# A change to a kernel

A Trainium2 kernel in Tile. Each change is traced through the code before it is run; then its result is given, and at the end why.

## The inputs

From the reference program:

~~~python
D_MODEL = 2048
BATCH = 1
SEQ = 1024
DEPTH = 1
DEC_BATCH = 8
DEC_SEQ = 16
PAST_LEN = 1024
CHUNK = 64
Q_BLOCK = 128
D_MIX = D_MODEL
D_POOL = D_MIX // 2
POOL_WINDOWS = (2, 4, 8, 16)
N_POOL_GROUPS = len(POOL_WINDOWS)
POOL_GROUP = D_POOL // N_POOL_GROUPS
POOL_HIST = max(POOL_WINDOWS) - 1
N_HEADS = 8
D_NOPE = 128
D_ROPE = 64
D_V = 128
D_MLA = N_HEADS * D_V
Q_RANK = D_MODEL // 4
KV_RANK = D_MODEL // 8
D_PLE = 256
ROPE_THETA = 10000.0
EPS = 1e-6
ATTN_SCALE = (D_NOPE + D_ROPE) ** -0.5
NEG_INF = -1e30
D_IN = 2 * D_POOL + Q_RANK + KV_RANK + D_ROPE + D_MLA
SPLIT_IDX = (D_POOL, 2 * D_POOL, 2 * D_POOL + Q_RANK, 2 * D_POOL + Q_RANK + KV_RANK,
             2 * D_POOL + Q_RANK + KV_RANK + D_ROPE)
kernel_name = 'hymba_pool_mla_streaming_step'
_drawn_inputs = setup_inputs
def setup_inputs(seed: int = 0) -> dict:
    key = jax.random.key(seed)
    ks = jax.random.split(key, 32)
    f32 = jnp.float32
    def nrm(k, shape, scale=1.0):
        return jax.random.normal(k, shape, f32) * scale
    def gain(k, n):
        return 1.0 + 0.1 * jax.random.normal(k, (DEPTH, n), f32)
    return {
        'x_prompt': nrm(ks[0], (BATCH, SEQ, D_MODEL)),
        'x_sample': nrm(ks[1], (DEC_BATCH, DEC_SEQ, D_MODEL)),
        'cache_ckv': nrm(ks[2], (DEPTH, DEC_BATCH, PAST_LEN, KV_RANK)),
        'cache_krope': nrm(ks[3], (DEPTH, DEC_BATCH, PAST_LEN, D_ROPE)),
        'state_pool': nrm(ks[4], (DEPTH, DEC_BATCH, POOL_HIST, D_POOL)),
        'p_prompt': nrm(ks[5], (DEPTH, BATCH, SEQ, D_PLE)),
        'p_sample': nrm(ks[6], (DEPTH, DEC_BATCH, DEC_SEQ, D_PLE)),
        'norm_g': gain(ks[7], D_MODEL),
        'w_in': nrm(ks[8], (DEPTH, D_MODEL, D_IN), D_MODEL ** -0.5),
        'q_norm_g': gain(ks[9], Q_RANK),
        'w_uq': nrm(ks[10], (DEPTH, Q_RANK, N_HEADS * (D_NOPE + D_ROPE)), Q_RANK ** -0.5),
        'kv_norm_g': gain(ks[11], KV_RANK),
        'w_ukv': nrm(ks[12], (DEPTH, KV_RANK, N_HEADS * (D_NOPE + D_V)), KV_RANK ** -0.5),
        'q_nope_g': gain(ks[13], D_NOPE),
        'q_rope_g': gain(ks[14], D_ROPE),
        'k_nope_g': gain(ks[15], D_NOPE),
        'k_rope_g': gain(ks[16], D_ROPE),
        'w_pool': nrm(ks[17], (DEPTH, N_POOL_GROUPS, POOL_GROUP, POOL_GROUP), POOL_GROUP ** -0.5),
        'pool_scale': gain(ks[18], D_POOL),
        'w_out': nrm(ks[19], (DEPTH, D_MIX, D_MODEL), D_MIX ** -0.5),
        'ple_norm_g': gain(ks[20], D_MODEL),
        'w_ple_gate': nrm(ks[21], (DEPTH, D_MODEL, D_MODEL), D_MODEL ** -0.5),
        'b_ple_gate': nrm(ks[22], (DEPTH, D_MODEL), 0.01),
        'w_ple': nrm(ks[23], (DEPTH, D_PLE, D_MODEL), D_PLE ** -0.5),
    }
def setup_inputs(seed=0):
    import zlib
    import numpy as np
    out = dict(_drawn_inputs(seed))
    spreads = {}
    factors = {'cache_ckv': 3.057,
     'cache_krope': 5.722,
     'q_norm_g': 8.0,
     'q_nope_g': 8.0,
     'q_rope_g': 8.0,
     'k_nope_g': 8.0,
     'ple_norm_g': 3.262,
     'b_ple_gate': 53.412}
    for name, (base, spread) in spreads.items():
        noise = np.random.default_rng([zlib.crc32(name.encode()), seed]).standard_normal(out[name].shape)
        drawn = base * np.exp(spread * noise) if base else spread * noise
        out[name] = __import__('jax').numpy.asarray(drawn.astype(out[name].dtype))
    for name, factor in factors.items():
        out[name] = (out[name] * factor).astype(out[name].dtype)
    return out
~~~

## The kernel

This version passes the check below. Parts that the changes do not touch are left out, as marked.

~~~python
from contextlib import ExitStack
import concourse.bass as bass
from concourse import mybir
F32 = mybir.dt.float32
F32R = mybir.dt.float32r
I32 = mybir.dt.int32
AF = mybir.ActivationFunctionType
ALU = mybir.AluOpType
AX = mybir.AxisListType
PSUM = bass.MemoryType.PSUM
DRAM = bass.MemoryType.DRAM
D = 2048
# ... lines 13 to 15 left out
NTOK = SEQ + NB * NS
P = 128
KT = D // P
TB = 384
NT = NTOK // TB
HIST = 15
H = 8
DN = 128
DR = 64
QR = 512
KVR = 256
# ... lines 27 to 31 left out
GAINS = (("norm_g", KT), ("ple_norm_g", KT), ("q_norm_g", 4), ("kv_norm_g", 2), ("b_ple_gate", KT), ("pool_scale", 8),
         ("q_nope_g", 1), ("k_nope_g", 1))
class K:
    def __init__(self, tc, io):
        self.tc, self.nc, self.io = tc, tc.nc, io
        self.n = 0
        self.queue = []
    def later(self, gen):
        if next(gen, self) is not self:
            self.queue.append(gen)
    def tick(self):
        self.queue = [g for g in self.queue if next(g, self) is not self]
    def name(self, s):
        self.n += 1
        return f"{s}_{self.n}"
    def t(self, pool, shape, tag, dt=F32, **kw):
        return pool.tile(shape, dt, tag=tag, name=self.name(tag), **kw)
    def split(self, hi, lo, src, scale=None, eng=None):
        nc = self.nc
        eng = eng or nc.vector
        if scale is None:
            nc.scalar.activation(hi, src, AF.Copy)
            eng.tensor_tensor(lo, src, hi, ALU.subtract)
        else:
            nc.scalar.activation(hi, src, AF.Copy, scale=scale)
            eng.scalar_tensor_tensor(lo, src, scale, hi, ALU.mult, ALU.subtract)
    def mm3(self, out, sh, sl, mh, ml, start, stop):
# ... lines 59 to 61 left out
        self.last = mm(out, sh, ml, start=False, stop=stop)
    def rsqrt(self, pool, y, v, tag):
# ... lines 64 to 66 left out
        ve.tensor_scalar(y.bitcast(I32), v.bitcast(I32), -0.5, RSQRT_SEED, ALU.mult, ALU.add)
        for _ in range(3):
            ve.tensor_tensor(a[:], y, y, ALU.mult)
            ve.scalar_tensor_tensor(a[:], a[:], -0.5, v, ALU.mult, ALU.mult)
            ve.scalar_tensor_tensor(y, a[:], 1.5, y, ALU.add, ALU.mult)
    def spread(self, pool, ps, out, r):
        nc = self.nc
        n = r.shape[1]
        rb = self.t(pool, [P, n, P], "sq")
# ... lines 76 to 78 left out
        nc.scalar.activation(out[:], ps[:, :n * P], AF.Copy)
def load_w(k, wp, src, chunks=range(KT // WKC), scales=None, bufs=5):
    nc = k.nc
    out = {}
    for c in chunks:
        raw = k.t(wp, [P, WKC, P], "wraw", bufs=3)
        nc.sync.dma_start(raw[:], src[:, c * WKC:(c + 1) * WKC, :])
        hi = k.t(wp, [P, WKC, P], "wh", F32R, bufs=bufs)
        lo = k.t(wp, [P, WKC, P], "wl", F32R, bufs=bufs)
        if scales is None:
            k.split(hi[:], lo[:], raw[:])
        else:
            for j in range(WKC):
                kt = c * WKC + j
                k.split(hi[:, j, :], lo[:, j, :], raw[:, j, :], scales[:, kt:kt + 1])
        out[c] = (hi, lo)
    return out
def project(k, ps, w, xh, xl, kts=range(KT)):
# ... lines 97 to 100 left out
class Quick:
    def __init__(self, k, wp, tp, ep, bank):
        self.k, self.wp, self.tp, self.ep, self.bank = k, wp, tp, ep, bank
        self.tail = lambda: None
    def raw(self, src, c):
        raw = self.k.t(self.wp, [P, 8, P], "wraw", bufs=3)
        self.k.nc.sync.dma_start(raw[:], src[:, 8 * c:8 * c + 8, :])
        return raw
    def hl(self, src, a=0, b=8):
        out = [self.k.t(self.wp, [P, 8, P], f"w{x}", F32R, bufs=5) for x in "hl"]
        self.k.split(out[0][:, a:b], out[1][:, a:b], src[:, a:b])
        return out
    def sums(self, src, c, rest):
        k, nc = self.k, self.k.nc
        sub = nc.vector.tensor_tensor
        r0, r1 = [self.raw(s, c) for s in src]
        w0 = self.hl(r0)
        a = k.t(self.tp, [P, 8, P], "wt", bufs=2)
        sub(a[:, :4], r1[:, :4], r0[:, :4], ALU.subtract)
        sub(a[:, 4:], r1[:, 4:], a[:, :4], ALU.subtract)
        w12 = self.hl(a)
        b = k.t(self.tp, [P, 8, P], "wt", bufs=2)
        sub(b[:, :4], r1[:, 4:], r1[:, :4], ALU.subtract)
        sub(b[:, 4:], r0[:, 4:], a[:, 4:], ALU.subtract)
        w34 = self.hl(b)
        w1 = self.hl(r1, 0 if rest else 4)
        return {1: (w0, 0), 2: (w0, 4), 5: (w12, 0), 6: (w12, 4), 7: (w34, 0), 4: (w34, 4), 3: (w1, 4),
                "rest": ((w0, 0), (w1, 0))}
    def product(self, ps, x, w, start, n=4):
        mm = self.k.nc.tensor.matmul
        (h, l), o = w
        for j in range(n):
            xh, xl = x[j]
            sh, sl = h[:, o + j, :], l[:, o + j, :]
            kw = dict(skip_group_check=not start)
            mm(ps, sh, xh[:], start=start and j == 0, stop=False, **kw)
            mm(ps, sl, xh[:], start=False, stop=False, **kw)
# ... lines 138 to 181 stand in the diff
    tc, nc, io = k.tc, k.nc, k.io
    es, left, xs, hs, ls = [ExitStack() for _ in range(5)]
    wp = es.enter_context(tc.tile_pool(name="p1w", bufs=1, side="right", reuse_waits="tile"))
    xp = es.enter_context(tc.tile_pool(name="p1x", bufs=1, side="right", reuse_waits="tile"))
    op = left.enter_context(tc.tile_pool(name="p1o", bufs=1, reuse_waits="tile"))
    hp = hs.enter_context(tc.tile_pool(name="p1h", bufs=1, reuse_waits="tile"))
    rp = xs.enter_context(tc.tile_pool(name="p1r", bufs=1, reuse_waits="tile"))
    pp = es.enter_context(tc.tile_pool(name="p1m", bufs=1, space=PSUM, reuse_waits="tile"))
    def bank():
        return k.t(pp, [P, 512], "mm", bufs=6)
    def aux_bank():
# ... lines 193 to 202 stand in the diff
    nc.scalar.activation(k.ones[:], k.ones[:], AF.Copy)
    R = k.t(hp, [P, 2 * TB], "R")
# ... lines 205 to 223 stand in the diff
    begun = set()
# ... lines 225 to 235 stand in the diff
        v = k.t(pool, [P, n], f"fv{n}")
# ... lines 237 to 243 stand in the diff
    def step(n=1):
# ... lines 245 to 262 stand in the diff
    def normalise():
        k.tick()
        for c in (0, 4, 1, 5, 2, 6, 3, 7):
            nc.vector.scalar_tensor_tensor(rows[c][:], rows[c][:], k.norm_g[:, c:c + 1], R[:], ALU.mult, ALU.mult)
    A = {}
    def put(n, j, src):
        hl = [k.t(op, [P, TB], f"{n}_{j}{x}", F32R) for x in "hl"]
        k.split(hl[0][:], hl[1][:], src)
        A[n, j] = hl
    def operands(j, a11, a12, a21, a22, s, put):
        sub = nc.vector.tensor_tensor
        put("11", j, a11)
        sub(s, a21, a22, ALU.add)
        put("S1", j, s)
        sub(s, s, a11, ALU.subtract)
        put("S2", j, s)
        put("12", j, a12)
        sub(a12, a12, s, ALU.subtract)
        put("S4", j, a12)
        sub(a21, a11, a21, ALU.subtract)
        put("S3", j, a21)
        put("22", j, a22)
    def first_operands(j):
        x, y = rows[j], rows[j + 4]
        operands(j, x[:, :TB], y[:, :TB], x[:, TB:], y[:, TB:], k.t(rp, [P, TB], "s")[:], put)
# ... lines 288 to 294 stand in the diff
    for i in range(EARLY):
        w, wn = wn, qk.hl(qk.raw(src[i + 1], 0)) if i + 1 < EARLY else None
        e = bank()[:, :TB]
        qk.product(e, X, (w, 0), True, 8)
        step(2)
        keep(i, 2, e, None)
    step(len(steps))
    xs.close()
    ap = hs.enter_context(tc.tile_pool(name="p1n", bufs=1, reuse_waits="tile"))
    qk.tp = es.enter_context(tc.tile_pool(name="p1t", bufs=1, side="right", reuse_waits="tile"))
    ep = qk.ep = es.enter_context(tc.tile_pool(name="p1e", bufs=1, side="right", reuse_waits="tile"))
    k.later(factors(ep, R2, 3, D))
    def key_weights(c):
        raw = k.t(wp, [P, 8, P], "wraw", bufs=3)
        nc.sync.dma_start(raw[:, :, :DR], io["w_kr"][:, 8 * c:8 * c + 8, :])
        hl = k.t(wp, [P, 8, P], "wh", F32R, bufs=5)
        k.split(hl[:, :, :DR], hl[:, :, DR:], raw[:, :, :DR])
        neg = k.t(wp, [P, 8, P], "wl", F32R, bufs=5)
        nc.vector.tensor_scalar_mul(neg[:, :4, :], hl[:, :4, :], -1.0)
# ... lines 314 to 319 stand in the diff
            for j in range(n):
                for y in range(2):
                    mm(ps, w[:, o + j, :], x[j][y][:], start=start and j + y == 0, stop=j + y == n,
                       skip_group_check=not start)
        def x(n):
            return [A[n, j] for j in range(4)]
        z, y, e = [bank()[:, :TB] for _ in range(3)]
        part(z, w, 0, x("11"), True)
# ... lines 328 to 344 stand in the diff
            c = 8 + 4 * h + j
            nc.sync.dma_start(a[i][:], io["xT"][t][:, c, :])
            nc.vector.scalar_tensor_tensor(a[i][:], a[i][:], k.norm_g[:, c:c + 1], R[:, t * TB:(t + 1) * TB],
                                           ALU.mult, ALU.mult)
        operands(j, *[x[:] for x in a], k.t(ap, [P, TB], "as")[:],
                 lambda n, j, s: nc.sync.dma_start(sc["sums"][:, 4 * OPS.index(n) + j, :], s))
    OPS = ("11", "S2", "12", "S1", "S3", "22", "S4")
    pairs = range(KR // 2)
    def chunk(c, prior, done, between, pairs=pairs):
        def weights(m):
# ... lines 355 to 372 stand in the diff
            raw = k.t(ap, [P, TB], f"a{j}")
            nc.sync.dma_start(raw[:], sc["sums"][:, 4 * OPS.index(n) + j, :])
            put(n, j, raw[:])
    hs.close()
    X = [last_block(1, j) for j in range(8)]
    def prior(i, t):
        q = k.t(ep, [P, TB], "q", bufs=3)
        nc.sync.dma_start(q[:], sc["part1"][t][:, i, :])
        return q
# ... lines 382 to 395 stand in the diff
        if kind in ("gp", "gm"):
            nc.scalar.activation(o[:], o[:], AF.Silu)
        nc.sync.dma_start(sc[kind][t][:, n, :], o[:])
        if kind not in ("ckv", "cq"):
            return
        if (kind, t) not in acc:
            acc[kind, t] = [k.t(lp, [P, TB], f"acc{t}"), 2 if kind == "ckv" else 4]
            nc.scalar.activation(acc[kind, t][0][:], o[:], AF.Square)
        else:
            sq = k.t(lp, [P, 3, P], "sq")
            nc.scalar.activation(sq[:].rearrange("p a b -> p (a b)"), o[:], AF.Square)
            nc.vector.tensor_tensor(acc[kind, t][0][:], acc[kind, t][0][:], sq[:].rearrange("p a b -> p (a b)"), ALU.add)
        acc[kind, t][1] -= 1
        if not acc[kind, t][1]:
            k.later(latent_factor(kind, t, acc[kind, t][0]))
    def ticks(m, i):
        k.tick()
    lp = ls.enter_context(tc.tile_pool(name="p1c", bufs=1, side="right", reuse_waits="tile"))
# ... lines 414 to 420 stand in the diff
    ls.close()
# ... lines 422 to 437 stand in the diff
    qk.pair(2 * last, 2 * last + 1, A, None, W, prior, finish, lambda i: mixer(last, i))
    qk.tail()
    left.close()
# ... lines 441 to 448 stand in the diff
def rope_tables(k, pool, tcos, tsin, gain2, scale):
    nc, io = k.nc, k.io
    g = k.t(pool, [P, 2, DR], "ropeg")
    nc.sync.dma_start(g[:], gain2.partition_broadcast(P))
    nc.sync.dma_start(tcos[:], io["rope_cos"])
    nc.sync.dma_start(tsin[:], io["rope_sin"])
    for tab, i in ((tcos, 0), (tsin, 1)):
        gb = g[:, i:i + 1, :].to_broadcast([P, 9, DR])
        nc.vector.scalar_tensor_tensor(tab[:], tab[:], float(scale), gb, ALU.mult, ALU.mult)
def rotate(k, out, xn, tmp, c, s, eng):
    h = DR // 2
    eng.tensor_tensor(tmp[..., :h], xn[..., h:], s[..., :h], ALU.mult)
    eng.tensor_tensor(tmp[..., h:], xn[..., :h], s[..., h:], ALU.mult)
    eng.tensor_tensor(xn, xn, c, ALU.mult)
    eng.tensor_tensor(out, xn, tmp, ALU.add)
def rope_key(k, lp, aux_bank, x, kc, ks, t, sc):
    nc = k.nc
    yield
    a = aux_bank()
# ... lines 468 to 470 left out
    hl = k.t(lp, [P, 3, P], "krhl")
    nc.scalar.activation(hl[:], av, AF.Copy)
    kr = k.t(lp, [P, 3, DR], "kr")
    nc.vector.tensor_tensor(kr[:], hl[:, :, :DR], hl[:, :, DR:], ALU.add)
    tmp = k.t(lp, [P, 3, DR], "krt")
    nc.vector.tensor_tensor(tmp[:], kr[:], kr[:], ALU.mult)
    v = k.t(lp, [P, 3], "krv")
    r = k.t(lp, [P, 3], "krr")
    nc.vector.tensor_reduce(v[:], tmp[:], AX.X, ALU.add)
    nc.vector.tensor_scalar(v[:], v[:], 1.0 / DR, EPS, ALU.mult, ALU.add)
    k.rsqrt(lp, r[:], v[:], "krs")
    nc.vector.tensor_tensor(kr[:], kr[:], r[:].unsqueeze(2).to_broadcast([P, 3, DR]), ALU.mult)
    o = k.t(lp, [P, 3, 2, DR], "kro")
# ... lines 484 to 487 left out
    yield
    yield
    b = aux_bank()
    for j in range(3):
        nc.tensor.transpose(b[:, j * P:(j + 1) * P], o[:, j, :, :].rearrange("p a c -> p (a c)"), k.ident[:])
    e = k.t(lp, [P, TB], "ev")
# ... lines 494 to 503 stand in the diff
        k.nc.sync.dma_start(raw, k.io["w_pool"][g])
        self.wh = k.t(pp, [P, 2, 256], "pwh", F32R)
        self.wl = k.t(pp, [P, 2, 256], "pwl", F32R)
        k.split(self.wh[:], self.wl[:], raw)
    def window(self, u, n, out, w, lead=()):
        k, pp, nc = self.k, self.pp, self.k.nc
        L = n + HIST
        shape = [P] + list(lead) + [L]
        cur = u
        step = 1
        i = 0
# ... lines 515 to 521 stand in the diff
        nc.vector.scalar_tensor_tensor(out, cur[..., HIST:], 1.0 / w, u[..., HIST:], ALU.mult, ALU.subtract)
        return cur
    def tile(self, ct, t):
        k, pp, nc, io = self.k, self.pp, self.k.nc, self.k.io
        src = self.sc["u"]
        g, c2 = divmod(ct, 2)
        w = 2 << g
        d = k.t(pp, [P, TB], "d")
        n = TB if t < NT - 1 else SEQ - TB * (NT - 1)
        u = k.t(pp, [P, HIST + TB], "u")
        if t == 0:
            nc.gpsimd.memset(u[:, :HIST], 0.0)
        else:
            nc.sync.dma_start(u[:, :HIST], src[t - 1][:, ct, TB - HIST:])
        nc.sync.dma_start(u[:, HIST:], src[t][:, ct, :])
        s = self.window(u[:, :HIST + n], n, d[:, :n], w)
        if t == 0:
            m = w - 1
            x = k.t(pp, [P, 16], "head")
            nc.vector.tensor_tensor(x[:, :m], s[:, HIST:HIST + m], self.inv[:, :m], ALU.mult)
            nc.vector.tensor_tensor(d[:, :m], x[:, :m], u[:, HIST:HIST + m], ALU.subtract)
        if t == NT - 1:
            nc.sync.dma_start(io["npool"][ct][:, 0, :], u[:, n:n + HIST])
            us = k.t(pp, [P, NB, HIST + NS], "us")
            nc.sync.dma_start(us[:, :, :HIST], io["state_pool"][ct])
# ... lines 547 to 560 stand in the diff
            for c in range(2):
                k.mm3(ps[:, :TB], self.wh[:, c, sl], self.wl[:, c, sl], hl[c][0][:], hl[c][1][:], c == 0, c == 1)
            nc.vector.scalar_tensor_tensor(gate[:], ps[:, :TB], k.pool_scale[:, n:n + 1], gate[:], ALU.mult, ALU.mult)
            nc.sync.dma_start(sc["mixp"][t][:, n, :], gate[:])
def consts(k):
    nc, io, cp = k.nc, k.io, k.cp
    n = io["gains"].shape[1]
    g = k.t(cp, [P, n], "gains")
    nc.sync.dma_start(g[:], io["gains"])
    o = 0
    for nm, w in GAINS:
        setattr(k, nm, g[:, o:o + w])
        o += w
    k.ident = k.t(cp, [P, P], "ident")
class Embed:
    def __init__(self, k, es, sc, banks, bufs=2):
        self.k, self.sc, self.banks, self.bufs = k, sc, banks, bufs
        self.at = None
        self.pl = es.enter_context(k.tc.tile_pool(name="p5a", bufs=1, side="right", reuse_waits="tile"))
        self.pp = es.enter_context(k.tc.tile_pool(name="p5p", bufs=1, space=PSUM, reuse_waits="tile"))
    def block(self, t, cts=range(KT), bank=None):
        k, nc, io, pl = self.k, self.k.nc, self.k.io, self.pl
        if t != self.at:
# ... lines 584 to 586 left out
            for c in range(2):
                raw = k.t(pl, [P, TB], "raw")
                nc.scalar.dma_start(raw[:], io["pT"][t][:, c, :])
                k.split(self.ph[:, c, :], self.pl_[:, c, :], raw[:])
        for ct in cts:
            raw = k.t(pl, [P, 2, P], "wraw", bufs=4)
            nc.scalar.dma_start(raw[:], io["w_ple"][ct])
            wh = k.t(pl, [P, 2, P], "wh", F32R, bufs=self.bufs)
            wl = k.t(pl, [P, 2, P], "wl", F32R, bufs=self.bufs)
            k.split(wh[:], wl[:], raw[:])
            ps = bank() if bank and ct % 3 else k.t(self.pp, [P, 512], "p", bufs=self.banks)
            for c in range(2):
                k.mm3(ps[:, :TB], wh[:, c, :], wl[:, c, :], self.ph[:, c, :], self.pl_[:, c, :], c == 0, c == 1)
            ev = k.t(pl, [P, TB], "ev", bufs=2)
            nc.vector.tensor_copy(ev[:], ps[:, :TB])
            nc.scalar.dma_start(self.sc["ple"][t][:, ct, :], ev[:])
class Shared:
    def __init__(self, k):
        self.left = ExitStack()
        pl = self.left.enter_context(k.tc.tile_pool(name="mid", bufs=1, reuse_waits="tile"))
        self.wkh = k.t(pl, [P, 2, H * DN], "wkh", F32R)
        self.wkl = k.t(pl, [P, 2, H * DN], "wkl", F32R)
    def late(self, k, es):
# ... lines 610 to 614 left out
        self.cnw = [k.t(pr, [P, KVR + 2], f"cnw{x}", F32R) for x in "hl"]
        for tl, v in zip(self.cnw, (1.0, 0.0)):
            k.nc.scalar.activation(tl[:, KVR:], k.ones[:, :2], AF.Copy, scale=v)
def phase2(k, sc, sh, fill):
    tc, nc, io = k.tc, k.nc, k.io
    NQ = H * NS
    es = ExitStack()
    pl = es.enter_context(tc.tile_pool(name="p2a", bufs=1, reuse_waits="tile"))
    def bank(tag):
        return k.t(pp, [P, 512], tag, bufs=5 if tag == "pb" else 2)
    def raw_w(shape, src):
        raw = k.t(pl, shape, "raw", bufs=2)
        nc.sync.dma_start(raw[:], src)
        return raw
    def latent(nm, j, n, g, sfx="", bufs=2):
        t, cols = blk(j)
        pool = pl if nm == "ckv" and not sfx else pq
        raw = k.t(pool, [P, n, P], "raw" + nm + sfx, bufs=bufs if nm == "ckv" else 1)
# ... lines 633 to 635 left out
        for i in range(n):
            nc.vector.scalar_tensor_tensor(raw[:, i, :], raw[:, i, :], g[:, i:i + 1], s[:], ALU.mult, ALU.mult)
        hi = k.t(pool, [P, n, P], nm + "h" + sfx, F32R, bufs=bufs)
        lo = k.t(pool, [P, n, P], nm + "l" + sfx, F32R, bufs=bufs)
        k.split(hi[:], lo[:], raw[:])
        if nm == "ckv":
# ... lines 642 to 645 left out
    def load_kv(c):
        sl = slice((c % 2) * 512, (c % 2 + 1) * 512)
        w = (wk, wv)[c // 2]
        k.split(w[0][:, :, sl], w[1][:, :, sl], raw_w([P, 2, 512], io["w_kv"][:, :, c * 512:(c + 1) * 512])[:])
    load_kv(0)
    ckv = {0: latent("ckv", 0, 2, k.kv_norm_g)}
    for c in range(1, 4):
        load_kv(c)
    ckv[1] = latent("ckv", 1, 2, k.kv_norm_g)
    gqk = k.t(pl, [P, 1], "gqk")
    nc.vector.scalar_tensor_tensor(gqk[:], k.q_nope_g, float(SCALE), k.k_nope_g, ALU.mult, ALU.mult)
    def inv_norms(*xs):
        v = k.t(pw, [P, len(xs), H], f"v{len(xs)}", bufs=2)
        r = k.t(pw, [P, len(xs), H], f"r{len(xs)}", bufs=2)
        for i, x in enumerate(xs):
            dim = x.shape[2]
            sq = k.t(pw, [P, H, dim], "sq")
            if dim == DN:
                for h in range(H):
                    nc.scalar.activation(sq[:, h, :], x[:, h, :], AF.Square, accum_out=v[:, i, h:h + 1])
            else:
                nc.scalar.activation(sq[:], x, AF.Square)
                nc.vector.tensor_reduce(v[:, i, :], sq[:], AX.X, ALU.add)
            nc.vector.tensor_scalar(v[:, i, :], v[:, i, :], 1.0 / dim, EPS, ALU.mult, ALU.add)
# ... lines 670 to 675 left out
    def keys(j):
        ch, cl, _ = ckv[j]
        kn = k.t(pw, [P, H, DN], "kn")
        vv = k.t(pw, [P, H, DN], "vv")
        for c in range(4):
# ... lines 681 to 686 left out
            src = ps[:].rearrange("p (h d) -> p h d", h=4)
# ... lines 688 to 703 left out
    def queries(j):
        ch, cl, _ = cq[j]
# ... lines 706 to 738 left out
    def hl(tag, shape, src):
        hi, lo = k.t(pw, shape, tag + "h", F32R), k.t(pw, shape, tag + "l", F32R)
        k.split(hi[:], lo[:], src)
        return hi, lo
# ... lines 743 to 752 left out
    def own_keys(c8):
# ... lines 754 to 766 left out
        for c in range(2):
# ... lines 768 to 771 left out
            sq = k.t(pw, [P, 4, DN], "sq")
# ... lines 773 to 794 left out
        raw = k.t(pl, [P, H, P], "raw", bufs=2)
# ... lines 796 to 800 left out
    pp = es.enter_context(tc.tile_pool(name="p2p", bufs=1, space=PSUM, reuse_waits="tile"))
    pq = es.enter_context(tc.tile_pool(name="p2c", bufs=1, reuse_waits="tile"))
    pw = es.enter_context(tc.tile_pool(name="p2b", bufs=1, reuse_waits="tile"))
# ... lines 804 to 809 left out
    ckv[8] = latent("ckv", 8, 2, k.kv_norm_g, "8", 1)
# ... lines 811 to 817 left out
    def query_steps(j):
        _, qn, qr = queries(j)
# ... lines 820 to 842 left out
        ckv[j], cq[j] = latent("ckv", j, 2, k.kv_norm_g), latent("cq", j, 4, k.q_norm_g)
# ... lines 844 to 854 left out
def out_units(k, pl, pp, wp, sc):
    nc, io = k.nc, k.io
    mix = [(k.t(pl, [P, 8, TB], f"M{t}h", F32R), k.t(pl, [P, 8, TB], f"M{t}l", F32R)) for t in range(NT)]
# ... lines 858 to 863 left out
    def units():
        w = load_w(k, wp, io["w_out"][0], range(2), bufs=4)
        for ct in range(KT):
            wn = load_w(k, wp, io["w_out"][ct + 1], range(2), bufs=4) if ct + 1 < KT else None
# ... lines 868 to 877 left out
def attend_prompt(k, sc):
    tc, nc, io = k.tc, k.nc, k.io
    es, left = ExitStack(), ExitStack()
    pl = left.enter_context(tc.tile_pool(name="p3a", bufs=1, reuse_waits="tile"))
# ... lines 882 to 903 left out
        raw = k.t(pl, [P, HW], "raw", bufs=4)
# ... lines 905 to 911 left out
    class Head:
        def __init__(self, h, first):
            self.h = h
            self.parts = [first]
            self.pts = {}
            self.gate = k.t(wl, [P, SEQ], "gate")
            self.out = k.t(wl, [P, SEQ], "out")
            for t in range(NT):
                n = min(TB, SEQ - t * TB)
                nc.sync.dma_start(self.gate[:, t * TB:t * TB + n], sc["gm"][t][:, h, :n])
# ... lines 922 to 954 left out
        def values(self, i):
            o = k.t(pp, [P, 256], "o", bufs=1)
            last = 2 * i + 1
# ... lines 958 to 972 left out
    wp = es.enter_context(tc.tile_pool(name="w", bufs=1, side="right", reuse_waits="tile"))
    fs = ExitStack()
    fp = fs.enter_context(tc.tile_pool(name="p3f", bufs=1, side="right", reuse_waits="tile"))
    pp = fs.enter_context(tc.tile_pool(name="p3p", bufs=1, space=PSUM, reuse_waits="tile"))
# ... lines 977 to 1001 left out
    for _ in units:
# ... lines 1003 to 1010 left out
def attend_samples(k, sc, sh, between, fill):
    tc, nc, io = k.tc, k.nc, k.io
    es = ExitStack()
    bp = es.enter_context(tc.tile_pool(name="p4w", bufs=1, side="right", reuse_waits="tile"))
    kp = tc.tile_pool(name="p4k", bufs=1, reuse_waits="tile")
    kb = kp.__enter__()
    pp = es.enter_context(tc.tile_pool(name="p4p", bufs=1, space=PSUM, reuse_waits="tile"))
# ... lines 1018 to 1032 left out
        raw = k.t(kb, [P, 2, HK * P], "raw", bufs=2)
# ... lines 1034 to 1044 left out
    def scores(b, f, l, q, ch, cl, ks):
# ... lines 1046 to 1048 left out
        for j in range(HK):
# ... lines 1050 to 1060 left out
            sq = k.t(kb, [P, H * DN], "sq", bufs=2)
# ... lines 1062 to 1137 left out
    with tc.issue_after(sh.last.ins):
        fill(lambda: k.t(pp, [P, 3, 512], "k", bufs=2)[:, 0, :])
    gate = k.t(bp, [P, H, P], "gate")
    nc.sync.dma_start(gate[:], sc["gm"][NT - 1][:, :, TB - P:])
    for g in range(4):
        raw = k.t(bp, [P, 2, 2 * DN], "raw", bufs=2)
# ... lines 1144 to 1146 left out
        k.split(wvh[:], wvl[:], raw[:])
        ps = k.t(pp, [P, 3, 512], "k", bufs=2)[:, 0, :2 * P].rearrange("p (a q) -> p a q", a=2)
        for i in range(2):
# ... lines 1150 to 1153 left out
            k.split(ph[:], pl_[:], pv[:, :, h, :, :].rearrange("p r b s -> p r (b s)"))
            for rt in range(2):
                k.mm3(ps[:, i, :], wvh[:, rt, hs], wvl[:, rt, hs], ph[:, rt, :], pl_[:, rt, :], rt == 0, rt == 1)
        gs = gate[:, 2 * g:2 * g + 2, :]
        nc.vector.tensor_tensor(gs, ps, gs, ALU.mult)
        nc.sync.dma_start(sc["mixm"][NT - 1][:, 2 * g:2 * g + 2, TB - P:], gs)
    es.close()
    yield
def phase5(k, sc, wp):
    tc, nc, io = k.tc, k.nc, k.io
    es = ExitStack()
    ep = es.enter_context(tc.tile_pool(name="p6e", bufs=1, reuse_waits="tile"))
    ms = ExitStack()
    mp = ms.enter_context(tc.tile_pool(name="p6m", bufs=1, reuse_waits="tile"))
    def bank():
        return k.t(pp, [P, 512], "mm", bufs=7)
    def ev():
        return k.t(ep, [P, TB], "ev", bufs=5)
    def block(pool, t, tag, n):
        return k.t(pool, [P, n, TB], f"{tag}{t}h", F32R), k.t(pool, [P, n, TB], f"{tag}{t}l", F32R)
    def fill(b, c, src):
        raw = ev()
        nc.sync.dma_start(raw[:], src)
        k.split(b[0][:, c, :], b[1][:, c, :], raw[:])
    mix = [block(mp, t, "M", KT // 2) for t in range(NT)]
    for t in range(NT):
        for c in range(KT // 2):
            fill(mix[t], c, sc["mixm"][t][:, c, :])
    yield
    pp = es.enter_context(tc.tile_pool(name="p6p", bufs=1, space=PSUM, reuse_waits="tile"))
    ap = es.enter_context(tc.tile_pool(name="p6a", bufs=1, side="right", reuse_waits="tile"))
    res = [block(ap, t, "A", KT) for t in range(NT - 1)]
    acc = [k.t(ep, [P, TB], f"R{t}") for t in range(NT)]
    half = range(KT // 2, KT)
    def w_out(ct):
        return load_w(k, wp, io["w_out"][ct], (2, 3), bufs=4)
    def w_gate(ct):
        return load_w(k, wp, io["w_ple_gate"][ct], scales=k.ple_norm_g, bufs=4)
    w = w_out(0)
    for ct in range(KT):
        wn = w_out(ct + 1) if ct + 1 < KT else None
        for t in range(NT):
            ps = bank()
            project(k, ps[:, :TB], w, *mix[t], half)
            h = ev()
            nc.sync.dma_start(h[:], sc["hp"][t][:, ct, :])
            nc.vector.tensor_tensor(h[:], ps[:, :TB], h[:], ALU.add)
            if t < NT - 1:
                k.split(res[t][0][:, ct, :], res[t][1][:, ct, :], h[:])
            else:
                nc.sync.dma_start(sc["h"][:, ct, :], h[:])
            if ct == 0:
                nc.scalar.activation(acc[t][:], h[:], AF.Square)
            else:
                sq = k.t(ep, [P, TB], "sq")
                nc.scalar.activation(sq[:], h[:], AF.Square)
                nc.gpsimd.tensor_tensor(acc[t][:], acc[t][:], sq[:], ALU.add)
        w = wn
    ms.close()
    w = w_gate(0)
    lp = es.enter_context(tc.tile_pool(name="p6l", bufs=1, reuse_waits="tile"))
    res.append(block(lp, NT - 1, "A", KT))
    for c in range(KT):
        fill(res[-1], c, sc["h"][:, c, :])
    R = acc
    for t in range(NT):
        a = k.t(pp, [P, 512], "aux")
        for j in range(3):
            nc.tensor.matmul(a[:, j:j + 1], acc[t][:, j * P:(j + 1) * P], k.ones[:, :1], start=True, stop=True)
        v = k.t(ep, [P, 3], "v", bufs=2)
        r = k.t(ep, [P, 3], "r", bufs=2)
        nc.vector.tensor_scalar(v[:], a[:, :3], 1.0 / D, EPS, ALU.mult, ALU.add)
        k.rsqrt(ep, r[:], v[:], "rs")
        k.spread(ep, k.t(pp, [P, 512], "aux"), R[t], r)
    for ct in range(KT):
        wn = w_gate(ct + 1) if ct + 1 < KT else None
        for t in range(NT):
            hi, lo = res[t]
            ps = bank()
            project(k, ps[:, :TB], w, hi, lo)
            e, g = ev(), ev()
            nc.sync.dma_start(e[:], sc["ple"][t][:, ct, :])
            h = ev()
            nc.gpsimd.tensor_tensor(h[:], hi[:, ct, :], lo[:, ct, :], ALU.add)
            nc.vector.tensor_tensor(g[:], ps[:, :TB], R[t][:], ALU.mult)
            nc.scalar.activation(g[:], g[:], AF.Sigmoid, bias=k.b_ple_gate[:, ct:ct + 1])
            nc.vector.tensor_tensor(g[:], g[:], e[:], ALU.mult)
            nc.vector.tensor_tensor(g[:], g[:], h[:], ALU.add)
            nc.sync.dma_start(io["yT"][ct][:, t, :], g[:])
        w = wn
    es.close()
    yield
# ... lines 1246 to 1252 stand in the diff
    sc["sums"] = k.t(dp, [P, 28, TB], "sums")
    sc["h"] = k.t(dp, [P, KT, TB], "h2")
    sc["kT"] = k.t(dp, [H, DN, SEQ], "kT")
    sc["v"] = k.t(dp, [H, P, 8, DN], "v")
    sc["qT"] = k.t(dp, [H, DN, SEQ], "qT")
    sc["qrT"] = k.t(dp, [H, DR, NTOK], "qrT")
    return sc
def layer(tc, io):
    k = K(tc, io)
    with tc.tile_pool(name="dram", bufs=1, space=DRAM) as dp, tc.tile_pool(name="const", bufs=1) as cp:
        sc = scratch(dp, k)
# ... lines 1264 to 1267 left out
        with ExitStack() as es:
# ... lines 1269 to 1279 left out
            samples = attend_samples(k, sc, shared, between, lambda bank: embed.block(2, bank=bank))
# ... lines 1281 to 1285 left out
        wp = next(prompt)
        last = phase5(k, sc, wp)
        next(last)
        next(prompt)
        next(last)
        next(prompt)
def layouts(np, i):
# ... lines 1293 to 1295 left out
    o["xT"] = c(x.reshape(NT, TB, KT, P).transpose(0, 3, 2, 1))
    o["xN"] = c(x.reshape(9, P, D))
    p = np.concatenate([i["p_prompt"].reshape(SEQ, 256), i["p_sample"].reshape(NB * NS, 256)])
    o["pT"] = c(p.reshape(NT, TB, 2, P).transpose(0, 3, 2, 1))
    w = i["w_in"][0]
    kr = 2048 + QR + KVR
    wn = np.concatenate([w[:, :kr], w[:, kr + DR:]], axis=1)
# ... lines 1303 to 1307 left out
    o["w_in"] = tiles(wn)
# ... lines 1309 to 1311 left out
    kv = i["w_ukv"][0].reshape(KVR, H, 2, DN)
# ... lines 1313 to 1315 left out
    o["gains"] = np.concatenate([cols(i[n]) for n, _ in GAINS], axis=1)
# ... lines 1317 to 1321 left out
    o["cache_n"] = c(ck.reshape(NB, 8, P, KVR).transpose(0, 2, 1, 3))
# ... lines 1323 to 1326 left out
    inv = (10000.0 ** (-np.arange(0, DR, 2) / DR)).astype(np.float32)
    ang = (pos[:, None] * inv[None, :]).astype(np.float64)
# ... lines 1329 to 1335 left out
_OUTS = {"yT": (KT, P, NT, TB), "ckvT": (NT, P, 2, TB), "krope": (P, 9, DR), "npool": (8, P, 9, HIST)}
def results(np, r):
    c = np.ascontiguousarray
    y = r["yT"].transpose(2, 3, 0, 1).reshape(NTOK, D)
    ckv = r["ckvT"].transpose(0, 3, 2, 1).reshape(NTOK, KVR)
    kr = r["krope"].transpose(1, 0, 2).reshape(NTOK, DR)
    pool = r["npool"].transpose(2, 3, 0, 1).reshape(9, HIST, 8 * P)
    return (c(y[:SEQ].reshape(1, SEQ, D)), c(y[SEQ:].reshape(NB, NS, D)),
            c(ckv[:SEQ].reshape(1, 1, SEQ, KVR)), c(kr[:SEQ].reshape(1, 1, SEQ, DR)), c(pool[:1].reshape(1, 1, HIST, 8 * P)),
            c(ckv[SEQ:].reshape(1, NB, NS, KVR)), c(kr[SEQ:].reshape(1, NB, NS, DR)),
            c(pool[1:].reshape(1, NB, HIST, 8 * P)))
def kernel(**inputs):
# ... lines 1348 to 1350 left out
    from concourse.bass_utils import run_bass_kernel_spmd
    arrays = layouts(np, {n: np.asarray(a) for n, a in inputs.items()})
    nc = bacc.Bacc("TRN2", target_bir_lowering=False, num_devices=1)
    io = {n: nc.dram_tensor(n, a.shape, F32, kind="ExternalInput").ap() for n, a in arrays.items()}
    for n, s in _OUTS.items():
        io[n] = nc.dram_tensor(n, s, F32, kind="ExternalOutput").ap()
# ... lines 1357 to 1360 left out
~~~

## The check

Each version is built for the chip and then run in the instruction-level simulator with its race detector on. The run must end, and the outputs must be finite and agree with the reference within bounds. A version can fail by a data race, a semaphore race, a deadlock, NaN or inf, wrong values, a read of memory that it has not written, or a refusal by the build. The simulator fills memory that was never written with NaN and refuses most reads of bytes that still belong to an earlier tile. Tile gives a tile its slot at its first write; tiles of one tag take their slots in the order in which the code first writes them, while other ready work may be reordered; a deadlock over slots is found when the kernel is built.

## Change 1, to the kernel above

~~~diff
--- before.py
+++ after.py
@@ -138,44 +138,62 @@
             self.k.last = mm(ps, sh, xl[:], start=False, stop=j == n - 1, **kw)
     def pair(self, c0, c1, A, X, W, prior, done, between):
         k, nc, ep = self.k, self.k.nc, self.ep
-        def plus(q, s):
-            if q is None:
-                return s
-            nc.vector.tensor_tensor(q[:], q[:], s[:], ALU.add)
-            return q
-        def bank():
-            return self.bank()[:, :TB]
+        add = nc.vector.tensor_tensor
+        def bank(*i):
+            ps = self.bank()[:, :TB]
+            if prior and i:
+                nc.scalar.activation(ps, prior(*i)[:], AF.Copy)
+            return ps
+        def tile(n, bufs=1):
+            return k.t(ep, [P, TB], n, bufs=bufs)
         def x(n):
             return [A[n, j] for j in range(4)]
-        a, b = bank(), bank()
+        start = not prior
+        a, b = bank(), bank(c0, 1)
+        q = prior and prior(c0, 0)
         self.product(a, x("11"), W[1], True)
-        s1 = k.t(ep, [P, TB], "s1", bufs=2)
+        s1 = tile("s1", 2)
         nc.scalar.activation(s1[:], a, AF.Copy)
-        self.product(b, x("S2"), W[6], True)
-        u2 = k.t(ep, [P, TB], "u2", bufs=2)
-        nc.vector.tensor_tensor(u2[:], b, s1[:], ALU.add)
+        d = bank(c1, 1)
+        self.product(b, x("S2"), W[6], start)
+        u2 = tile("u2", 2)
+        add(u2[:], b, s1[:], ALU.add)
         self.tail()
         between(0)
+        e = [X and bank(c0, 2)]
         self.product(a, x("12"), W[2], False)
-        done(c0, 0, a, prior(c0, 0))
-        d = bank()
-        self.product(d, x("S1"), W[5], True)
+        done(c0, 0, a, q)
+        self.product(d, x("S1"), W[5], start)
         between(1)
+        e.append(X and bank(c1, 2))
         self.product(b, x("S3"), W[7], False)
-        u3 = k.t(ep, [P, TB], "u3")
-        nc.vector.tensor_tensor(u3[:], b, s1[:], ALU.add)
-        done(c1, 1, d, plus(prior(c1, 1), u3))
+        u3 = tile("u3")
+        add(u3[:], b, s1[:], ALU.add)
+        if prior:
+            done(c1, 1, d, u3)
+        else:
+            v22 = tile("q", 3)
+            add(v22[:], d, u3[:], ALU.add)
         if X:
             for i, ct in enumerate((c0, c1)):
                 between(2 + i)
-                e = bank()
-                self.product(e, X, W["rest"][i], True, 8)
-                done(ct, 2, e, prior(ct, 2))
+                self.product(e[i], X, W["rest"][i], start, 8)
+                done(ct, 2, e[i], None)
+        if prior:
+            q = prior(c1, 0)
+            add(u2[:], u2[:], q[:], ALU.add)
         def tail():
             self.product(b, x("22"), W[4], False)
-            done(c0, 1, b, plus(prior(c0, 1), s1))
-            self.product(d, x("S4"), W[3], False)
-            done(c1, 0, d, plus(prior(c1, 0), u2))
+            if prior:
+                done(c0, 1, b, s1)
+                self.product(d, x("S4"), W[3], False)
+                done(c1, 0, d, u2)
+            else:
+                v21 = done(c0, 1, b, s1)
+                self.product(d, x("S4"), W[3], False)
+                done(c1, 1, v21, v22, ALU.subtract)
+                add(u2[:], u2[:], v22[:], ALU.subtract)
+                done(c1, 0, d, u2)
             self.tail = lambda: None
         self.tail = tail
 def phase1(k, sc):
@@ -193,10 +211,10 @@
         return k.t(pp, [P, 512], "aux", bufs=2)
     first = {"u": 0, "gp": 8, "cq": 16, "ckv": 20, "gm": 22}
     kinds = [("ckv", i) for i in range(2)] + [("cq", i) for i in range(4)]
-    kinds += [(n, i) for n in ("gp", "u", "gm") for i in range(8)]
+    kinds += [(n, i) for n in ("u", "gp", "gm") for i in range(8)]
     src = [io["w_in"][first[n] + i] for n, i in kinds]
     KR = len(kinds)
-    EARLY = 16
+    EARLY = 22
     qk = Quick(k, wp, None, None, bank)
     k.ones = k.t(k.cp, [P, P], "ones")
     nc.vector.memset(k.ones[:], 1.0)
@@ -205,19 +223,20 @@
     R2 = k.t(xp, [P, TB], "R2")
     def o_tile():
         return k.t(xp, [P, TB], "o", bufs=3)
-    def keep(i, t, ps, q):
+    def keep(i, t, ps, q, op=ALU.add):
         o = o_tile()
         if q is None:
             nc.scalar.activation(o[:], ps, AF.Copy)
         else:
-            nc.vector.tensor_tensor(o[:], ps, q[:], ALU.add)
+            nc.vector.tensor_tensor(o[:], q[:], ps, op)
         nc.sync.dma_start(sc["part1"][t][:, i, :], o[:])
+        return o[:]
     def last_block(c, j):
         i = 8 * c + j
-        raw = o_tile()
-        nc.sync.dma_start(raw[:], io["xT"][2][:, i, :])
+        raw = (o_tile() if c else k.t(rp, [P, 2 * TB], f"x{j}"))[:, :TB]
+        nc.sync.dma_start(raw, io["xT"][2][:, i, :])
         hl = [k.t(xp, [P, TB], f"X{j}{x}", F32R) for x in "hl"]
-        k.split(hl[0][:], hl[1][:], raw[:], k.norm_g[:, i:i + 1])
+        k.split(hl[0][:], hl[1][:], raw, k.norm_g[:, i:i + 1])
         if c == 0:
             squares(R2, raw, raw)
         return hl
@@ -225,11 +244,11 @@
     def squares(acc, raw, sq):
         if id(acc) not in begun:
             begun.add(id(acc))
-            nc.scalar.activation(acc[:], raw[:], AF.Square)
+            nc.scalar.activation(acc[:], raw, AF.Square)
         else:
-            nc.scalar.activation(sq[:], raw[:], AF.Square)
-            nc.vector.tensor_tensor(acc[:], acc[:], sq[:], ALU.add)
-    def factors(pool, acc, n, dim):
+            nc.scalar.activation(sq, raw, AF.Square)
+            nc.vector.tensor_tensor(acc[:], acc[:], sq, ALU.add)
+    def factors(pool, acc, n, dim, wait=1):
         a = aux_bank()
         for j in range(n):
             nc.tensor.matmul(a[:, j:j + 1], acc[:, j * P:(j + 1) * P], k.ones[:, :1], start=True, stop=True)
@@ -237,7 +256,8 @@
         r = k.t(pool, [P, n], f"fr{n}")
         nc.vector.tensor_scalar(v[:], a[:, :n], 1.0 / dim, EPS, ALU.mult, ALU.add)
         k.rsqrt(pool, r[:], v[:], f"frs{n}")
-        yield
+        for _ in range(wait):
+            yield
         for j in range(0, n, 3):
             k.spread(pool, aux_bank(), acc[:, j * P:(j + 3) * P], r[:, j:j + 3])
     steps = []
@@ -245,18 +265,22 @@
         for _ in range(n):
             if steps:
                 steps.pop(0)()
-    w0 = qk.raw(src[0], 0)
-    consts(k)
-    X = [last_block(0, 0)]
-    wn = qk.hl(w0)
-    X += [last_block(0, j) for j in range(1, 8)]
+    raw = k.t(wp, [P, 8, P], "wraw", bufs=3)
+    wn = [k.t(wp, [P, 8, P], f"w{x}", F32R, bufs=5) for x in "hl"]
+    X = []
+    for a, b in ((0, 1), (1, 2), (2, 4), (4, 8)):
+        nc.sync.dma_start(raw[:, a:b, :], src[0][:, a:b, :])
+        if a == 0:
+            consts(k)
+        k.split(wn[0][:, a:b], wn[1][:, a:b], raw[:, a:b])
+        X += [last_block(0, j) for j in range(a, b)]
     nc.sync.dma_start(k.ident[:], io["ident"])
     rows = []
     def row(c):
         raw = k.t(rp, [P, 2 * TB], f"x{c}" if c < 8 else "xs", bufs=1 if c < 8 else 2)
         for t in range(2):
             nc.scalar.dma_start(raw[:, t * TB:(t + 1) * TB], io["xT"][t][:, c, :])
-        squares(R, raw, k.t(rp, [P, 2 * TB], "sq") if c < 8 else raw)
+        squares(R, raw[:], (k.t(rp, [P, 2 * TB], "sq") if c < 8 else raw)[:])
         rows.append(raw)
     def norms():
         k.later(factors(rp, R, 6, D))
@@ -288,7 +312,7 @@
     def square_rest(i):
         raw = o_tile()
         nc.sync.dma_start(raw[:], io["xT"][2][:, i, :])
-        squares(R2, raw, raw)
+        squares(R2, raw[:], raw[:])
     steps += [lambda c=c: row(c) for c in range(16)] + [norms, normalise]
     steps += [lambda j=j: first_operands(j) for j in range(4)]
     steps += [lambda i=i: square_rest(i) for i in range(8, 16)]
@@ -314,6 +338,7 @@
         return hl, neg
     def key(c, prior, done):
         w, neg = key_weights(c)
+        q = [prior and prior(KR, t) for t in range(3)]
         mm = nc.tensor.matmul
         def part(ps, w, o, x, start):
             n = len(x)
@@ -328,17 +353,14 @@
         s1 = k.t(ep, [P, TB], "s1", bufs=2)
         nc.scalar.activation(s1[:], z, AF.Copy)
         part(z, w, 4, x("12"), False)
-        done(KR, 0, z, prior(KR, 0))
+        done(KR, 0, z, q[0])
         part(y, neg, 0, x("S3"), True)
         part(y, w, 4, x("22"), False)
-        q = prior(KR, 1)
-        if q is None:
-            q = s1
-        else:
-            nc.vector.tensor_tensor(q[:], q[:], s1[:], ALU.add)
-        done(KR, 1, y, q)
+        if prior:
+            nc.vector.tensor_tensor(s1[:], q[1][:], s1[:], ALU.add)
+        done(KR, 1, y, s1)
         part(e, w, 0, X, True)
-        done(KR, 2, e, prior(KR, 2))
+        done(KR, 2, e, q[2])
     def second_operands(j):
         a = [k.t(ap, [P, TB], f"a{i}") for i in range(4)]
         for i, (t, h) in enumerate(((0, 0), (0, 1), (1, 0), (1, 1))):
@@ -355,18 +377,17 @@
             return qk.sums(src[2 * m:2 * m + 2], c, c or 2 * m >= EARLY)
         W = weights(pairs[0])
         for m in pairs:
+            if m == 2:
+                key(c, prior, done)
             Wn = weights(m + 1) if m + 1 in pairs else None
             qk.pair(2 * m, 2 * m + 1, A, X if c or 2 * m >= EARLY else None, W, prior, done, lambda i: between(m, i))
             W = Wn
-    def none(i, t):
-        return None
     def prepare(m, i):
         if i == 1 and m in (3, 5, 7, 9):
             second_operands((m - 3) // 2)
         if i == 0:
             k.tick()
-    key(0, none, keep)
-    chunk(0, none, keep, prepare)
+    chunk(0, None, keep, prepare)
     qk.tail()
     for n in OPS:
         for j in range(4):
@@ -382,14 +403,16 @@
     acc = {}
     def latent_factor(kind, t, a):
         yield
-        yield from factors(lp, a, 3, KVR if kind == "ckv" else QR)
+        yield from factors(lp, a, 3, KVR if kind == "ckv" else QR, 3)
         nc.sync.dma_start(sc["s_" + kind][t][:], a[:])
     def finish(i, t, ps, q):
         kind, n = kinds[i] if i < KR else ("kr", 0)
         o = o_tile()
-        nc.vector.tensor_tensor(o[:], ps, q[:], ALU.add)
+        if q is not None:
+            nc.vector.tensor_tensor(o[:], ps, q[:], ALU.add)
+            ps = o[:]
         if t == 2:
-            nc.vector.tensor_tensor(o[:], o[:], R2[:], ALU.mult)
+            nc.vector.tensor_tensor(o[:], ps, R2[:], ALU.mult)
         if kind == "kr":
             k.later(rope_key(k, lp, aux_bank, o, kc, ks, t, sc))
             return
@@ -414,7 +437,6 @@
     kc = k.t(lp, [P, 9, DR], "kc")
     ks = k.t(lp, [P, 9, DR], "ks")
     rope_tables(k, lp, kc, ks, io["k_rope_g2"], 1.0)
-    key(1, prior, finish)
     chunk(1, prior, finish, ticks, range(6))
     while k.queue:
         k.tick()
@@ -422,16 +444,17 @@
     mp = es.enter_context(tc.tile_pool(name="p1p", bufs=1, side="right", reuse_waits="tile"))
     inv = k.t(mp, [P, 16], "inv")
     nc.sync.dma_start(inv[:], io["inv_cnt"])
-    pool = Pool(k, mp, aux_bank, inv, sc, wp, o_tile)
+    pool = Pool(k, mp, aux_bank, inv, sc, wp)
     def mixer(m, i):
-        if m >= 8 and i == 0:
-            g = m - 8
+        if i == 0 and m < 11:
+            for ct in {6: (0, 1, 2), 7: (3, 4), 8: (5,), 9: (6,), 10: (7,)}[m]:
+                steps.extend([lambda t=t: pool.tile(ct, t) for t in range(NT)])
+        if i == 0 and m > 8:
+            g = m - 9
             if g < 4:
                 steps.append(lambda: pool.weights(g))
-                for t in range(NT):
-                    steps.extend([lambda c=c, t=t: pool.tile(2 * g + c, t) for c in range(2)])
-                    steps.append(lambda t=t: pool.mix(g, t))
-        step(3)
+                steps.extend([lambda t=t: pool.mix(g, t) for t in range(NT)])
+        step(2 if i < 2 else 1)
     chunk(1, prior, finish, mixer, range(6, KR // 2 - 1))
     last = KR // 2 - 1
     W = qk.sums(src[2 * last:], 1, True)
@@ -441,8 +464,9 @@
     yield
     for i in range(2):
         e = bank()[:, :TB]
-        qk.product(e, X, W["rest"][i], True, 8)
-        finish(2 * last + i, 2, e, prior(2 * last + i, 2))
+        nc.scalar.activation(e, prior(2 * last + i, 2)[:], AF.Copy)
+        qk.product(e, X, W["rest"][i], False, 8)
+        finish(2 * last + i, 2, e, None)
         step(len(steps))
     es.close()
     yield
@@ -494,10 +518,9 @@
     nc.scalar.activation(e[:], b[:, :TB], AF.Copy)
     nc.sync.dma_start(sc["krT2"][t][:], e[:])
 class Pool:
-    def __init__(self, k, pp, aux_bank, inv, sc, wp, tile_o):
+    def __init__(self, k, pp, aux_bank, inv, sc, wp):
         self.k, self.pp, self.aux, self.inv, self.sc = k, pp, aux_bank, inv, sc
-        self.wp, self.tile_o = wp, tile_o
-        self.hl = [None, None]
+        self.wp = wp
     def weights(self, g):
         k, pp = self.k, self.pp
         raw = k.t(self.wp, [P, 8, P], "wraw", bufs=3)[:, :4, :].rearrange("p (a b) c -> p a (b c)", a=2)
@@ -515,7 +538,7 @@
         while step < w:
             nxt = k.t(pp, shape, f"s{i % 2}")
             a = 2 * step - 1
-            nc.gpsimd.tensor_tensor(nxt[..., a:L], cur[..., a:L], cur[..., a - step:L - step], ALU.add)
+            nc.vector.tensor_tensor(nxt[..., a:L], cur[..., a:L], cur[..., a - step:L - step], ALU.add)
             cur = nxt
             step *= 2
             i += 1
@@ -547,14 +570,19 @@
             nc.vector.tensor_copy(us[:, :, HIST:], u[:, HIST + n:].rearrange("p (b s) -> p b s", b=NB))
             self.window(us[:], NS, d[:, n:].rearrange("p (b s) -> p b s", b=NB), w, (NB,))
             nc.sync.dma_start(io["npool"][ct][:, 1:, :], us[:, :, NS:])
-        self.hl[c2] = [k.t(pp, [P, TB], f"d{x}{c2}", F32R) for x in "hl"]
-        k.split(*[x[:] for x in self.hl[c2]], d[:])
+        nc.sync.dma_start(self.sc["d"][t][:, ct, :], d[:])
     def mix(self, g, t):
         k, pp, nc, sc = self.k, self.pp, self.k.nc, self.sc
-        hl = self.hl
+        hl = []
+        for c in range(2):
+            raw = k.t(pp, [P, TB], "d")
+            nc.sync.dma_start(raw[:], sc["d"][t][:, 2 * g + c, :])
+            d = [k.t(pp, [P, TB], f"d{x}{c}", F32R) for x in "hl"]
+            k.split(d[0][:], d[1][:], raw[:])
+            hl.append(d)
         for o in range(2):
             n = 2 * g + o
-            gate = self.tile_o()
+            gate = k.t(pp, [P, TB], "ev")
             nc.sync.dma_start(gate[:], sc["gp"][t][:, n, :])
             ps = self.aux()
             sl = slice(o * P, (o + 1) * P)
@@ -1246,7 +1274,7 @@
 def scratch(dp, k):
     sc = {}
     for n, w in (("ckv", 2), ("cq", 4), ("gp", 8), ("gm", 8), ("mixp", 8), ("mixm", 8), ("hp", KT), ("ple", KT),
-                 ("u", 8), ("part1", 31)):
+                 ("u", 8), ("d", 8), ("part1", 31)):
         sc[n] = [k.t(dp, [P, w, TB], f"{n}{t}") for t in range(NT)]
     for n in ("s_ckv", "s_cq", "krT2"):
         sc[n] = [k.t(dp, [P, TB], f"{n}{t}") for t in range(NT)]
~~~

### Trace

1. Hunks, in order.
- `Quick.pair`: in chunk 1, ScalarE copies earlier partial sums into the `mm` banks and matmuls start there with `start=False`. In chunk 0, differences are stored. `v22` uses tag `q`.
- `phase1` head: the order of `kinds` becomes ckv, cq, u, gp, gm; `EARLY` goes from 16 to 22.
- `keep`, `last_block`, `squares`: `keep` takes an operator and returns `o[:]`; for c == 0 the raw block sits in `rp` tag `x{j}`.
- `factors`: a `wait` count.
- Prologue: the first weights load in four pieces.
- `key`: three `q` tiles are read first; the call moves to m == 2 in `chunk`.
- `finish`: accepts `q` None; the latent factors wait 3 ticks.
- `mixer`: new step lists, `step(2 if i < 2 else 1)`.
- Tail products after the yield: seeded bank.
- `Pool`: `window` on VectorE; `d` goes through DRAM `sc["d"]`; the gate moves to tag `ev`.
- `scratch`: adds `d`, 8 columns per t.

2. Does the algebra of `pair` hold? Chunk 0 stores v21 at (c0,1). `done(c1, 1, v21, v22, ALU.subtract)` reaches `tensor_tensor(o[:], q[:], ps, op)`, which is v22 - v21. At (c1,0) it stores d + u2 - v22, that is v12 - v22. In chunk 1, b starts from v21 and d from v22 - v21. `done(c1,1,d,u3)` therefore carries v22 - v21 + v21 = v22. The last sum, d + u2, carries (v22 - v21) + v21 + (v12 - v22) = v12. `done(c0,1,b,s1)` carries v21. All four agree.

3. Does a matmul without `start` add onto a ScalarE seed? The Trainium skill's PSUM page says ScalarE writes leave the has_written bits alone, and that such a matmul adds only where the bit is set. The `mm` pool has six banks, all cycled in chunk 0 by matmuls writing 384 columns on 128 partitions, so columns 0..383 carry set bits. Every `start=True` use (`a`, `z`, `y`, `e` in `key`) sets the same columns again. The seed covers `[:, :TB]`, the same columns. The seed adds correctly.

4. Bank slots, six. Entering a pair, the old b and d are live. New b, a and d make five. `self.tail()` precedes `bank(c0, 2)` in code, so e0 is the sixth at most, and e1 follows the last read of a. At m == 2, old b, old d, z, y, e make five; pair 2's b is the sixth, and z frees one for a. No cycle.

5. Weight slots at m == 2, five per tag. Pair 1's w34 and w1 stay until the tail emitted in pair 2; pair 2 has four sets; `key` adds one. Key's set is first written after pair 2's last set, so both old sets must be released. Their last readers are `product(b, x("22"), W[4], False)` and `product(d, x("S4"), W[3], False)`, which write banks already held and need no new bank or `o` slot. They may be scheduled ahead of key's matmuls. This does not lock.

6. `o` slots, three. In chunk 1 the three key results wait for `rope_key`, while pair 1's tail, emitted in pair 2, wants a fourth `o` before `between(0)` in code. The rope readers, emitted in that tick, depend on the three `o` tiles and aux banks, not on the fourth; lines 468 to 470 are left out, but they stand between `aux_bank()` and the copy of `av`. No cycle shows.

7. Latent factors with wait 3. The three ckv factors enter on pair 1's first tick and spread on its fourth. `fr3` has one slot, so the second waits for the first spread; the third holds one aux bank at most, leaving one of two for that spread. The queue empties before `key`. It proceeds.

8. `finish` with `q` None: `o` would be unwritten for t != 2. The only such calls are `done(ct, 2, e[i], None)` and `finish(2 * last + i, 2, e, None)`, both t == 2, where `nc.vector.tensor_tensor(o[:], ps, R2[:], ALU.mult)` writes it. `EARLY` 22 gives m < 11 no `X` in chunk 0, and `keep(i, 2, e, None)` stores those columns for i = 0..21.

9. Prologue: `consts(k)` runs at a == 0, before the first `last_block` reads `k.norm_g`. The pieces 0:1, 1:2, 2:4, 4:8 cover all eight. `row(c)` takes tag `x{c}` after the block's raw is released.

10. Space with `mp` open, in bytes: const 1280 as printed, `wp` 53248, `xp` 30720, `op` 86016, `wt` 8192, `ep` about 13920, `mp` about 19232 with the new `ev`. The sum is 212608 against about 212,800. It fits on the printed tiles; const tiles in lines 1264 to 1267 would be unseen.

11. Are u and gp finished before `mixer` reads them? u columns 0..7 are pairs 3..6; gp is pairs 7..10. At m = 6 the tail of pair 5 is already emitted, so u 0..5 exist; at m = 7 u 6 and 7 exist. `mix(0)` is queued at m = 9, after pair 7's tail. The intended order is sound.

12. Which ct does each queued step carry? The line is `steps.extend([lambda t=t: pool.tile(ct, t) for t in range(NT)])` inside `for ct in {6: (0, 1, 2), ...}[m]`. Only t is bound as a default; ct is a variable of the `mixer` call, read when the lambda runs. The only runner in that path is `step(2 if i < 2 else 1)`, after the loop. At m = 6, i = 0 nine lambdas are queued and ct has ended at 2. All nine then run `pool.tile(2, t)`: t = 0, 1, 2 three times over. At m = 7 the six lambdas all use ct = 4. At m = 8, 9, 10 there is one ct each, so 5, 6, 7 are right. The capture of `g` is harmless, since g takes one value per call.

13. What is missing follows. `nc.sync.dma_start(self.sc["d"][t][:, ct, :], d[:])` is the sole writer of `sc["d"]`; columns 0, 1 and 3 are never written for any t. `io["npool"][ct]` is not written for 0, 1 and 3 either. The first reader is `mix(0, 0)`: `nc.sync.dma_start(raw[:], sc["d"][t][:, 2 * g + c, :])` with column 0. Each tile `sc["d"][t]` does have a writer (column 2), but these bytes hold the fill of never-written memory, NaN. The split and `mm3` would carry it into `gate`, `mixp` and every output token. No schedule avoids this, since the writes do not exist.

14. Weighing. The seeded banks, slots and algebra close; space closes narrowly on the printed figures. The late-bound `ct` is certain: group 0's mix should read scratch that nothing wrote. That read is met before any NaN reaches an output, so the forecast is an unwritten read, with NaN as its consequence.

Verdict before the run: it reads memory that it has not written, or goes out of bounds (chance of passing: 3 in 100).

### Result

The version produced NaN or inf.

~~~text
NonfiniteError: d0_28_87 has 49152 nan elements, 100%
~~~

## Trying a fix

Steps 12 and 13 found this fault: `d0_28_87` is the DRAM scratch `sc["d"][0]`, and the 49152 nan elements are 128 partitions by 384 columns, one whole `ct` column that nobody wrote. The repair binds `ct` in the lambda beside `t`.

~~~diff
--- before.py
+++ after.py
@@ -449,5 +449,5 @@
         if i == 0 and m < 11:
             for ct in {6: (0, 1, 2), 7: (3, 4), 8: (5,), 9: (6,), 10: (7,)}[m]:
-                steps.extend([lambda t=t: pool.tile(ct, t) for t in range(NT)])
+                steps.extend([lambda ct=ct, t=t: pool.tile(ct, t) for t in range(NT)])
         if i == 0 and m > 8:
             g = m - 9
~~~

Each queued step now carries its own `ct`, so all eight columns of `sc["d"]` and all `npool` rows are written, before `mix` of that group in the queue. Five steps run per pair: 9, 6, 3 queued at m = 6, 7, 8, then more, drained by `step(len(steps))`. Tiles and counts of slots stay the same. What remains is a second fault hidden behind the NaN, such as a numeric bound or a race. Chance of passing: 84 in 100.

The patched version passed the check.

The pass confirms that binding `ct` cures the fault in the simulator; the patched version was not run on a chip. Nothing of the change is given up, and no other printed lambda needs mending.

The forecast's "Five steps run per pair" is false. `step(2 if i < 2 else 1)` over four calls runs six, so three steps are left after m = 6 and after m = 7, and none after m = 8. The steps queued at m = 9 to 12 (7, 7, 4 and 4) leave 1, 2, 0 and 0, so the queue is empty after m = 12 and `step(len(steps))` has nothing left to drain, against the forecast. No run tested a hunk alone.

## Why change 1 failed

The rule is Python's and comes from the code: a lambda looks up a loop variable when it runs, not when it is made, unless a default fixes it.

Before the change, `steps.extend([lambda c=c, t=t: pool.tile(2 * g + c, t) for c in range(2)])` bound both loop variables, and `g` took one value per call of `mixer`. The new loop over `ct` was left unbound.

A chip would be harmed (not run): it would use whatever those scratch bytes held, and `npool` entries 0, 1 and 3 would never be stored.

The trace in hindsight. The trace was right about the cause, but its verdict classed the failure as a read of unwritten memory, while the check reported the NaN that such a read returns. Steps 12 and 13 decided it, and both hold. Step 6 rested partly on left-out lines 468 to 470, step 10 on there being no const tiles in 1264 to 1267. The patched version differs from the failing one only in that lambda, so its pass settles the doubts about seeded banks, slots and space for the simulator.

To carry over. When a change queues lambdas inside a loop to be run later, check that each loop variable which changes before they run has its value fixed when the lambda is made, as a default does, and list which scratch columns the calls really write against those the consumer reads.
